# A change to a kernel

A Trainium2 kernel in raw Bass. Each change is traced through the code before it is run; then its result is given, and at the end why.

## The inputs

From the reference program:

~~~python
D_MODEL = 1024
BATCH = 1
SEQ = 256
DEPTH = 2
CTX_LEN = 256
GRID_W = 64
HEAD_DIM = 64
N_GROUPS = 4
GROUP_W = D_MODEL // N_GROUPS
MIX_W = N_GROUPS * GROUP_W
HEADS_PER_GROUP = GROUP_W // HEAD_DIM
CHUNK = 128
DIFF_D = HEAD_DIM // 2
NA_ROWS = 8
NA_COLS = 16
NA_QCOLS = 16
NA_KCOLS = 32
N_EXPERTS = 16
EXPERT_FF = D_MODEL
CAPACITY_FACTOR = 2
ROPE_BASE = 10000.0
EPS = 1e-6
DIFF_Q_BLOCK = 128
A_END = 2 * GROUP_W
B_END = A_END + GROUP_W
C_END = B_END + 3 * GROUP_W
IN_W = C_END + 3 * GROUP_W
N_MIXERS = 2
N_LRU_LAYERS = (DEPTH + 1) // 2
N_POOL_LAYERS = DEPTH // 2
D_FF = 11 * D_MODEL // 4
D_RNN = 5 * D_MODEL // 4
LRU_HEADS = 16
LRU_HEAD_DIM = D_RNN // LRU_HEADS
CONV_WIDTH = 4
LRU_C = 8.0
POOL_WINDOWS = (2, 4, 8, 16)
POOL_GROUPS = len(POOL_WINDOWS)
POOL_GROUP_DIM = D_MODEL // POOL_GROUPS
PLE_DIM = 256
RMS_EPS = 1e-6
_drawn_inputs = setup_inputs
def setup_inputs(seed=0):
    out = dict(first_inputs(seed))
    for name, value in second_inputs(seed + 1).items():
        if name != "x":
            out[name + "_2"] = value
    return out
def setup_inputs(seed=0):
    import zlib
    import numpy as np
    out = dict(_drawn_inputs(seed))
    spreads = {}
    factors = {'norm1_g': 5.895,
     'norm2_g': 5.801,
     'head_out_g': 4.436,
     'sgu_b': 199.858,
     'diff_qn_g': 8.0,
     'diff_kn_g': 8.0,
     'diff_lambda': 3.467,
     'na_qn_g': 8.0,
     'na_kn_g': 8.0,
     'na_rpb': 8.0,
     'lru_conv_b_2': 167.872,
     'lru_b_a_2': 200.0,
     'lru_b_x_2': 200.0,
     'pool_b_2': 56.217,
     'ple_norm_2': 194.432,
     'ffn1_norm_2': 8.0,
     'mix_norm_2': 5.462,
     'lru_w_a_2': 41.592,
     'lru_w_x_2': 23.392,
     'lru_a_param_2': 37.936,
     'pool_scale_2': 6.268,
     'ffn2_norm_2': 8.0,
     'lru_w_in_2': 8.0,
     'lru_conv_w_2': 8.0,
     'lru_w_out_2': 8.0,
     'ple_w_gate_2': 2.841}
    for name, (base, spread) in spreads.items():
        noise = np.random.default_rng([zlib.crc32(name.encode()), seed]).standard_normal(out[name].shape)
        drawn = base * np.exp(spread * noise) if base else spread * noise
        out[name] = jnp.asarray(drawn.astype(out[name].dtype))
    for name, factor in factors.items():
        out[name] = (out[name] * factor).astype(out[name].dtype)
    return out
~~~

## The kernel

This version passes the check below. Parts that the changes do not touch are left out, as marked.

~~~python
from contextlib import ExitStack
import math
import numpy as np
import concourse.bass as bass
from concourse import mybir
F32 = mybir.dt.float32
F32R = mybir.dt.float32r
BF16 = mybir.dt.bfloat16
ALU = mybir.AluOpType
ACT = mybir.ActivationFunctionType
AX = mybir.AxisListType.X
P = 128
D = 1024
KT = D // P
N = 256
# ... lines 16 to 18 left out
HEADS, HEAD = 4, 64
GROUP = HEADS * HEAD
# ... lines 21 to 47 left out
CONST = {"ident": P, "slot_row": CAP, "slot_col": 1, "band_c": P // DIFF, "band_d": P // HEAD, "cos": 4 * DIFF, "sin": 4 * DIFF}
# ... lines 49 to 53 left out
    for key, width in parts.items():
# ... lines 55 to 85 left out
def before(name, layer):
    return COUNTS[name] * layer
# ... lines 88 to 100 left out
def build(nc, dram, out_t):
    ctx = ExitStack()
    with ctx:
# ... lines 104 to 106 left out
        def sem(name):
            if name not in sems:
                sems[name] = ctx.enter_context(nc.semaphore(name))
            return sems[name]
# ... lines 111 to 130 left out
        mean_w = bass.AP(mean_col[:, :].tensor, mean_col[:, :].offset, [list(mean_col[:, :].ap[0]), [0, P]])
# ... lines 132 to 135 left out
        ps = ctx.enter_context(nc.psum_tensor("ps", [P, 8, 512], F32))
        def part(lo, hi):
# ... lines 138 to 146 stand in the diff
        fourier_in = part(12288, 13312).rearrange("p (c f) -> p c f", c=2)
        w_t = part(12288, 13312).rearrange("p (b k f) -> p b k f", b=2, k=4)
# ... lines 149 to 161 left out
        def biases(q, h):
            at = rel_bias[:, q, h, :]
            none = 2048 + columns(ATT, "no_bias").start
            return bass.AP(at.tensor, at.offset, [list(at.ap[0]), [none - N * (HEADS * q + h), 2], [1, N]])
        y_sq = att[:, columns(ATT, "cos_n").start:columns(ATT, "sin_n").stop]
# ... lines 167 to 208 left out
        ident = const[:, columns(CONST, "ident")]
# ... lines 210 to 246 left out
        chunk_at = {}
        loads, halved = [], []
        def stream(key, *chunks):
            chunk_at[key] = len(loads)
            for dmas, floats in chunks:
                loads.append(dmas)
                halved.append(floats)
        PLAIN, HALVED = (1, 0), (1, SLOT)
        for l in range(LAYERS):
            if l == 0:
                stream(("ada", 0), *[PLAIN] * 4)
            stream(("w_in", l), HALVED, HALVED, HALVED, (2, SLOT), (1, KT * GROUP))
            if l == 0:
                for step in range(1, 5):
                    stream(("ada", step), *[PLAIN] * 4)
            stream(("w_out", l), HALVED, HALVED)
# ... lines 263 to 284 left out
        parts_of = [2 if n >= chunk_at["ffn", 0] and f else 1 for n, f in enumerate(halved)]
        for l in range(LAYERS):
            for c in range(2):
                parts_of[chunk_at["w_in", l] + c] = 2
        parts_of[chunk_at["w_out", 1] + 1] = 2
# ... lines 290 to 302 stand in the diff
                slot_free.append(0)
                rest_free.append(0)
# ... lines 305 to 307 left out
            slot_of.append(slots[0])
            rest_of.append(slots[-1])
            slot_free.append(last_user.get(slots[0], -1) + 1)
            rest_free.append(last_user.get(slots[-1], -1) + 1)
# ... lines 312 to 318 left out
        def loaded(eng, n, j=0):
            if n in home_of:
                eng.wait_ge(sem("homes_loaded"), 16 * sum(len(a) for a in HOME_PIECES))
                return
# ... lines 323 to 337 stand in the diff
                dve.tensor_tensor(rest, slot(n)[:, at], lead, ALU.subtract).then_inc(sem("chunk_halved"), 1)
        def units(l):
# ... lines 340 to 344 left out
        def _(sp):
            loaded = sem("setup_loaded")
            sp.dma_start(cond_in[:, :, :], dram["cond_t"]).then_inc(loaded, 16)
            sp.dma_start(x_res[:, :, :], dram["tokens"]).then_inc(loaded, 16)
            sp.dma_start(vec1[:, :, :], dram["vec1"]).then_inc(loaded, 16)
            sp.dma_start(const[:, :], dram["const"]).then_inc(loaded, 16)
# ... lines 351 to 358 left out
            def tables(n):
# ... lines 360 to 362 left out
                loaded_tables.append(n)
# ... lines 364 to 368 left out
            def head_tables(l):
                if l > 0:
                    sp.wait_ge(sem("qk_ready"), 2 + before("qk_ready", l - 1))
                    sp.wait_ge(sem("sgu_done"), 1 + before("sgu_done", l - 1))
# ... lines 373 to 475 left out
        def _(pool):
            for l in range(LAYERS):
                if l == 0:
                    pool.wait_ge(sem("setup_loaded"), 16 * 4)
                pool.wait_ge(sem("qk_t_act"), 1 + before("qk_t_act", l))
                pool.wait_ge(sem("qk_t_dve"), 1 + before("qk_t_dve", l))
# ... lines 482 to 492 left out
                pool.wait_ge(sem("qk_t_act"), 3 + before("qk_t_act", l))
                pool.wait_ge(sem("qk_t_dve"), 3 + before("qk_t_dve", l))
# ... lines 495 to 541 left out
        def lead(act, d, gain):
            act.activation(h_lead[:, d, :], x_res[:, d, 0:N], ACT.Copy, scale=gain(d)).then_inc(sem("norm_led"), 1)
        def rest(dve, i, d, gain):
            dve.wait_ge(sem("norm_led"), KT * sum(in_halves(j) for j in range(i)) + d + 1)
# ... lines 546 to 637 left out
        def norm_tile(eng, i, k):
            eng.wait_ge(sem("norm_halved"), KT * sum(in_halves(j) for j in range(i)) + k + 1)
        SC = GROUP // P
# ... lines 641 to 650 left out
        def _(pe):
# ... lines 652 to 662 left out
            def stay_busy(bank, times):
                one = zeros[:, :]
                four = bass.AP(one.tensor, one.offset, [list(one.ap[0]), [0, 4], list(one.ap[1])])
                for _ in range(times):
                    pe.matmul(ps[:, bank, :], one, four, start=True, stop=True, skip_group_check=True)
# ... lines 668 to 674 stand in the diff
            def wide(bank, w, lo, both, start, stop):
                release(pe.matmul(ps[:, bank, :], w[0][:, lo:lo + P], both, start=start, stop=False, skip_group_check=True))
                return pe.matmul(ps[:, bank, 0:N], w[1][:, lo:lo + P], both[:, 0:N], start=False, stop=stop, skip_group_check=True)
            def chunk(n):
                loaded(pe, n)
            def ada_group(step):
                ada_products(step)
                ada_turn(step)
            def ada_products(step, pieces=range(KT // 2)):
                n = chunk_at["ada", step]
                if 0 in pieces:
                    pe.wait_ge(sem("cond_ready"), 2)
                    pe.wait_ge(sem("ada_mod"), step + 1)
                for k in (2 * i + half for i in pieces for half in range(2)):
                    if k % 2 == 0:
                        chunk(n + k // 2)
                    for j in range(4):
                        at = 2048 * (k % 2) + 512 * j
                        mm = pe.matmul(ps[32 * j:32 * j + 32, 7, :], cond[:, k, :], slot(n + k // 2)[:, at:at + 512],
                                       start=k == 0, stop=k == KT - 1)
                        if k == 0 and j == 0:
                            release(mm)
                    if k % 2:
                        mm.then_inc(weights_used, 1)
# ... lines 699 to 709 left out
            def first_ada_turn(half):
                pe.wait_ge(sem("ada_rows"), half + 1)
                for b in range(2):
                    own = slice(256 * half + P * b, 256 * half + P * b + P)
                    mm = pe.transpose(ps[:, 6, own], ada_rows[:, own], ident)
                mm.then_inc(sem("ada_turned"), 1)
            def ada_turn(step):
                pe.wait_ge(sem("ada_rows"), step + 2)
                for b in range(4):
                    mm = pe.transpose(ps[:, 7, P * b:P * b + P], ada_rows[:, P * b:P * b + P], ident)
                mm.then_inc(sem("ada_turned"), 1)
            def projection(l):
# ... lines 722 to 762 left out
                while j < len(jobs):
# ... lines 764 to 769 left out
                    for k in range(KT):
                        if t == 0 and k * parts_of[base + c] % KT == 0:
                            halved_chunk(base + c, k * parts_of[base + c] // KT)
# ... lines 773 to 779 left out
                    if c not in [a[0] for a in jobs[j:]]:
                        owed[0] += 1
# ... lines 782 to 813 stand in the diff
                pe.wait_ge(sem("rows_loaded"), 32 + before("rows_loaded", l))
                for h in range(HEADS):
                    v = gated[:, 0:tiles, GROUP + HEAD * h:GROUP + HEAD * h + HEAD]
# ... lines 817 to 819 left out
            def turn_qk(l, which):
                src = (qk_c, qk_d)[which]
                if which == 0:
                    for engine in ("act", "dve"):
                        pe.wait_ge(sem(f"proj_read_{engine}"), sum(j[4] == engine for j in proj_jobs(l)) + before(f"proj_read_{engine}", l))
                pe.wait_ge(sem("qk_ready"), which + 1 + before("qk_ready", l))
                for b in range(4):
                    for t in range(4 if l == 0 or b >= 2 else 2):
                        mm = pe.transpose(ps[:, b, P * t:P * t + P], src[:, t, P * b:P * b + P], ident)
# ... lines 829 to 831 left out
            def attention_c(l):
                todo = units(l)
                pe.wait_ge(sem("qk_t_act"), 2 + before("qk_t_act", l))
                pe.wait_ge(sem("qk_t_dve"), 2 + before("qk_t_dve", l))
                def scores(u):
                    q, h = todo[u]
# ... lines 838 to 845 stand in the diff
                                  qk_t[:, 2 + (2 * h + m) // 4, lo:lo + width], start=True, stop=True)\
# ... lines 847 to 868 stand in the diff
                    for j in range(tiles):
                        mm = pe.matmul(ps[:, 7, at:at + HEAD], w_t[:, u % 2, j, :],
                                       vals[:, lo // P + j, HEAD * h:HEAD * h + HEAD], start=j == 0, stop=j == tiles - 1)
                    mm.then_inc(sem("c_pv"), 1)
            def attention_d(l):
                todo = units(l)
                pe.wait_ge(sem("qk_t_act"), 4 + before("qk_t_act", l))
                pe.wait_ge(sem("qk_t_dve"), 4 + before("qk_t_dve", l))
# ... lines 877 to 887 left out
                def turn(u):
# ... lines 889 to 891 left out
                    for j in range(keys(todo[u][0])[1] // P):
                        mm = pe.transpose(ps[:, 4 + u % 2, P * j:P * j + P], expo[:, u % 4, P * j:P * j + P], ident)
                    mm.then_inc(sem("d_turned"), 1)
                turn(0)
                for u, (q, h) in enumerate(todo):
                    if u + 2 < len(todo):
                        scores(u + 2)
                    if l == 0 and u in ADA_UNITS:
                        i = ADA_UNITS.index(u)
                        ada_products(3 + i // 4, (i % 4,))
                    if l == 0 and u in (6, 13):
                        ada_turn(3 if u == 6 else 4)
# ... lines 904 to 915 left out
            def merge(l):
                tiles = 4 if l == 0 else 2
                width = P * tiles
                if l:
                    stay_busy(5, 5)
                for k in range(KT):
                    if k % 2 == 0:
                        if k and (l or k == 6):
                            stay_busy(5, (0, 2, 3, 4)[k // 2] if l else 6)
# ... lines 925 to 929 left out
                    for t in range(tiles):
                        mm = pe.transpose(ps[:, Y_BANKS[k], P * t:P * t + P], ycat[:, t, P * k:P * k + P], ident)
                    mm.then_inc(sem("y_turned"), 1)
                def mix_product(d, k):
                    at = 512 * k + P * (d % 4)
                    mm = exact(ps[:, MIX_BANKS[d], 0:width], half_cols(halves(chunk_at["w_out", l] + d // 4), at, at + P),
# ... lines 936 to 938 left out
                n = chunk_at["w_out", l]
# ... lines 940 to 944 left out
                for d in range(2, KT):
                    if d >= 6:
                        pe.wait_ge(sem("mix_added"), d - 5 + before("mix_added", l))
                    for k in range(KT):
                        if d == 4 and k * parts_of[n + 1] % KT == 0:
                            halved_chunk(n + 1, k * parts_of[n + 1] // KT)
# ... lines 951 to 954 left out
                        spread_shift(l)
                    if d == 5:
# ... lines 957 to 962 stand in the diff
                mm.then_inc(sem("logits"), 1)
            def spread_shift(l):
                pe.wait_ge(sem("logits"), 2 + before("logits", l))
                for s in range(2 if l == 0 else 1):
                    col = ident[0:2, s:s + 1]
                    row = bass.AP(col.tensor, col.offset, [list(col.ap[0]), [0, P]])
                    pe.matmul(ps[:, 7, EXPERTS * s:EXPERTS * s + EXPERTS], row, shift_rows, start=True, stop=True)
            def token_logits(l, batch):
# ... lines 971 to 976 left out
                if batch:
                    mm.then_inc(sem("logits"), 1)
            def sum_logits(l):
                pe.wait_ge(sem("logits"), 4 + before("logits", l))
# ... lines 981 to 983 left out
                mm.then_inc(sem("logits"), 1)
            def turn_tokens(l, j):
                half, t, bank = tokens_of(l, j)
                for k in range(4):
                    mm = pe.transpose(ps[:, bank, P * k:P * k + P], scaled_x(l, 4 * half + k)[:, P * t:P * t + P], ident)
                mm.then_inc(sem("h_turned"), 1)
            def token_means(l):
# ... lines 991 to 993 left out
                for t in range(4 if l == 0 else 2):
                    own, out = slice(P * t, P * t + P), ps[:, 7, 64 + t:65 + t]
# ... lines 996 to 1029 left out
            def gather_half(l, half):
# ... lines 1031 to 1037 left out
                for b in range(banks):
# ... lines 1039 to 1053 left out
                    if l == half == s == 0 and pair == 3:
                        pe.wait_ge(sem("ada_mod"), 7)
# ... lines 1056 to 1373 left out
            stay_busy(5, 38)
            pe.wait_ge(sem("setup_loaded"), 16 * 4)
            for l in range(LAYERS):
                norm_pe(pe, release, 2 * l)
                if l == 0:
                    first_ada_products(0, 0)
                    stay_busy(5, 6)
                    first_ada_products(0, 1)
                    stay_busy(5, 2)
                    first_ada_turn(0)
                    stay_busy(5, 9)
                else:
                    stay_busy(6, 4)
                projection(l)
                if l == 0:
                    pe.wait_ge(sem("tables_loaded"), 16 * 4)
# ... lines 1390 to 1398 stand in the diff
                pe.wait_ge(sem("c_out"), (4 if l == 0 else 2) + before("c_out", l))
                if l == 0:
                    ada_group(2)
# ... lines 1402 to 1415 left out
            stay_busy(7, 3)
            for j, d in enumerate(PLE_ORDER):
                pe.wait_ge(sem("norm_squares"), KT * LAST_NORM + j + 1)
                mm = pe.matmul(ps[:, mean_bank(LAST_NORM), 0:N], mean_w, squares(LAST_NORM)[:, d, :], start=j == 0, stop=j == KT - 1)
                if j == 4:
                    stay_busy(7, 4)
            mm.then_inc(sem("norm_mean"), 1)
        @block.scalar
        def _(act):
# ... lines 1425 to 1429 left out
            def ada_group(step):
                act.wait_ge(weights_used, chunk_at["ada", step] + 4)
                act.activation(ada_rows, ps[:, 7, :], ACT.Copy).then_inc(sem("ada_rows"), 1)
            def first_ada(half):
                act.wait_ge(weights_used, chunk_at["ada", 0] + 2 * half + 2)
                own = slice(256 * half, 256 * half + 256)
                act.activation(ada_rows[:, own], ps[:, 7, own], ACT.Copy).then_inc(sem("ada_rows"), 1)
            def projection(l, chunks, tiles=range(4)):
                for j, (c, t, lo, width, engine) in enumerate(proj_jobs(l)):
# ... lines 1439 to 1443 left out
                    elif c < 2:
                        ins = act.activation((qk_c, qk_d)[c][:, t, lo:lo + width], ps[:, j % 6, 0:width], ACT.Copy)
                    else:
                        tokens = 2 * N if l == 0 else N
                        ins = act.activation(fourier_in[:, t, 0:tokens], ps[:, j % 6, 0:tokens], ACT.Copy)
# ... lines 1449 to 1452 left out
            def qk_stats(l):
# ... lines 1454 to 1460 left out
                halve_lead(act, chunk_at["w_in", l] + 4)
# ... lines 1462 to 1464 left out
                for w in range(2):
                    act.activation(dst[:, :, w, :], src[:, :, 1 - w, :], ACT.Copy).then_inc(sem("c_swapped"), 1)
            def gate_stats(l):
# ... lines 1468 to 1470 left out
                act.activation(sq_v[:, 0:GROUP * tiles].rearrange("p (t f) -> p t f", t=tiles),
                               gated[:, 0:tiles, GROUP:2 * GROUP], ACT.Square).then_inc(sem("mix_squares"), 1)
                act.wait_ge(sem("mix_sums"), 3 + before("mix_sums", l))
                mix_std(96, 96 + 4 * tiles, HEAD)
# ... lines 1475 to 1484 stand in the diff
                    width = 512 if l == 0 or b >= 2 else N
                    act.activation(qk_t[:, b, 0:width], ps[:, b, 0:width], ACT.Copy).then_inc(sem("qk_t_act"), 1)
            def attention_c(l):
                todo = units(l)
                def softmax(u):
# ... lines 1490 to 1499 stand in the diff
                    softmax(u)
                for u, (q, h) in enumerate(todo):
# ... lines 1502 to 1504 left out
                        act.wait_ge(sem("c_pv"), u - 1 + before("c_pv", l))
                    act.activation(w_t[:, u % 2, 0:width // P, :].rearrange("p k f -> p (k f)"), ps[:, 6, 0:width],
# ... lines 1507 to 1512 stand in the diff
                    width = keys(todo[u][0])[1]
                    act.wait_ge(sem("d_max"), u + 1 + before("d_max", l))
                    if todo[u][0] < 2:
                        act.activation(expo[:, u % 4, :], expo[:, u % 4, :], ACT.Exp, bias=d_max[:, u:u + 1], scale=-1.0,
# ... lines 1517 to 1520 left out
                    act.activation(expo[:, u % 4, 0:width], ps[:, u % 3, 0:width], ACT.Exp, bias=d_max[:, u:u + 1],
                                   accum_out=d_den[:, u:u + 1]).then_inc(sem("d_exp"), 1)
                softmax(0)
                for u in range(len(todo)):
                    if l == 0 and u in (5, 12):
                        ada_group(3 if u == 5 else 4)
# ... lines 1527 to 1530 left out
                    if l == 0 and u == len(todo) // 2:
                        halve_lead(act, chunk_at["w_out", l])
# ... lines 1533 to 1538 left out
                    act.activation(w_t[:, u % 2, 0:width // P, :].rearrange("p k f -> p (k f)"), ps[:, 4 + u % 2, 0:width],
                                   ACT.Copy).then_inc(sem("d_wt"), 1)
            def y_squares(l, piece):
# ... lines 1542 to 1545 left out
                if piece == 0:
                    act.wait_ge(sem("sgu_done"), 1 + before("sgu_done", l))
                    act.wait_ge(sem("fourier_read"), tiles // 2 + before("fourier_read", l))
# ... lines 1549 to 1552 left out
                act.activation(y_sq[:, 0:tiles * heads * HEAD].rearrange("p (t f) -> p t f", t=tiles),
                               ycat[:, 0:tiles, lo:lo + heads * HEAD], ACT.Square).then_inc(sem("y_squares"), 1)
# ... lines 1555 to 1566 left out
            def route(l):
# ... lines 1568 to 1573 left out
                act.activation(logit[:, 0:EXPERTS * tiles], logit[:, 0:EXPERTS * tiles], ACT.Exp).then_inc(sem("logits_exp"), 1)
# ... lines 1575 to 1592 left out
            def experts(l):
# ... lines 1594 to 1596 left out
                for e in range(EXPERTS):
# ... lines 1598 to 1603 left out
                    if e == 0:
                        for s in range(streams):
                            act.wait_ge(sem("spread"), s + 1 + before("spread", l))
                            act.activation(aff_bc, ps[:, 4:8, 0:N], ACT.Copy).then_inc(sem("aff_copied"), 1)
# ... lines 1608 to 1618 left out
            def ffn_evict(i, c):
# ... lines 1620 to 1623 left out
                act.activation(gates, ps[:, bank:bank + 2, N:2 * N], ACT.Copy).then_inc(sem("ffn_products_rest"), 1)
# ... lines 1625 to 1627 left out
                act.activation(hidden, ps[:, up:up + 2, N:2 * N], ACT.Copy).then_inc(sem("ffn_products_rest"), 1)
# ... lines 1629 to 1631 left out
                act.activation(hid[:, 2 * c:2 * c + 2, 0:N], hidden, ACT.Copy).then_inc(sem("ffn_led"), 1)
# ... lines 1633 to 1636 left out
            def down_rest(i, d):
                if not narrow(i, d):
                    act.wait_ge(sem("ffn_summed"), KT * i + d + 1)
                    act.activation(down_f[:, d % 2, :], ps[:, d, N:2 * N], ACT.Copy).then_inc(sem("ffn_down_rest"), 1)
# ... lines 1641 to 1664 left out
            def lru():
# ... lines 1666 to 1681 left out
                for o in range(RT):
                    act.activation(l_a[:, o, :], l_r[:, o, :], ACT.Exp, scale=lru_s[5][:, o:o + 1]).then_inc(sem("lru_a"), 1)
# ... lines 1684 to 1695 left out
                for o in range(RT):
                    act.wait_ge(sem("lru_out"), o + 1)
                    act.activation(y_lead[:, o, :], l_gate[:, o, :], ACT.Copy).then_inc(sem("lru_led"), 1)
# ... lines 1699 to 1706 left out
            def pool_gains():
                n, gain = chunk_at["pool", 0], norm_gain("mix_norm", 1)
                loaded(act, n)
                for k in range(KT):
                    w = slot(n)[:, GROUP * k:GROUP * k + GROUP]
                    act.activation(w, w, ACT.Copy, scale=gain(k)).then_inc(sem("pool_gained"), 1)
# ... lines 1713 to 1784 left out
            for l in range(LAYERS):
# ... lines 1786 to 1789 left out
                if l == 0:
                    act.activation(exp_table, eps_col[:, 0:1], ACT.Sqrt)
                    halve_lead(act, n, 0)
# ... lines 1793 to 1795 left out
                    halve_lead(act, n, 1)
# ... lines 1797 to 1799 left out
                    halve_lead(act, n + 1)
                    first_lead(act, 1, 1)
                    projection(l, (0,))
                    halve_lead(act, n + 2)
                    projection(l, (1,))
                else:
                    norm_act_by_stream(act, 2, rstd, 0)
                    halve_lead(act, n, 1)
# ... lines 1808 to 1810 left out
                    halve_lead(act, n + 1)
                    norm_in_lead(act, 2, shift, (1,))
                    projection(l, (0, 1), range(2))
                    halve_lead(act, n + 2)
                    projection(l, (0, 1), range(2, 4))
                halve_lead(act, n + 3)
                if l == 0:
                    act.wait_ge(sem("setup_made"), SETUP["lru_abs"])
                    act.activation(lru_s[1][:, :], lru_s[0][:, :], ACT.Exp, scale=-1.0).then_inc(sem("lam_exp"), 1)
                act.wait_ge(sem("lam_sum"), l + 1)
                act.activation(lam_sum, lam_sum, ACT.Exp).then_inc(sem("lam_exp"), 1)
                qk_stats(l)
                projection(l, (2,))
                gate_stats(l)
                projection(l, (4,))
# ... lines 1826 to 1833 stand in the diff
                if l == 0:
                    ada_group(2)
                attention_d(l)
# ... lines 1837 to 1848 left out
                halve_lead(act, chunk_at["w_out", l] + 1)
# ... lines 1850 to 1852 left out
                if l == 0:
                    halve_lead(act, chunk_at["w_in", 1], 0)
            n, gain, start = chunk_at["ffn", 0], norm_gain("ffn1_norm", 0), LAST_GROUP + before("moe_added", 1)
            halve_lead(act, n, 0)
            for d in range(KT):
                act.wait_ge(sem("moe_added"), start + d + 1)
                lead(act, d, gain)
                if d == 1:
                    halve_lead(act, n, 1)
            for d in range(KT):
                square(act, 2 * LAYERS, d)
            halve_lead(act, n + 1)
# ... lines 1865 to 1875 left out
        def _(dve):
# ... lines 1877 to 1886 left out
            def ada_group(step):
                l, i = divmod(step, 3)
                dve.wait_ge(sem("ada_turned"), step + 2)
                turned = ps[:, 7, :].rearrange("p (b j s) -> p j b s", b=4, j=4)[:, :, :, 0:2]
                bias = vec1[:, l, 16 * i:16 * i + 16].rearrange("p (j b) -> p j b", b=4)
                dst = mod[:, l, 16 * i:16 * i + 16, :].rearrange("p (j b) s -> p j b s", b=4)
                for s in range(2):
                    ins = dve.tensor_tensor(dst[:, :, :, s], turned[:, :, :, s], bias, ALU.add)
                    if s == 0:
                        link(ins)
                ins.then_inc(sem("ada_mod"), 1)
                dve.wait_ge(sem("ada_mod"), step + 2)
            def first_ada(half):
# ... lines 1900 to 1910 left out
                ins.then_inc(sem("ada_mod"), 1)
                dve.wait_ge(sem("ada_mod"), half + 1)
# ... lines 1913 to 1950 left out
            def qk_norms(l):
# ... lines 1952 to 1961 left out
                halve_rest(dve, chunk_at["w_in", l] + 4)
                dve.wait_ge(sem("c_swapped"), 2 + before("c_swapped", l))
                sw = swapped.rearrange("p (t f) -> p t f", t=4)
                for t in range(4):
                    for src, table in ((qk_c[:, t, :], rope_cos), (sw[:, t, :], rope_sin)):
                        v = src.rearrange("p (w g d) -> p w g d", w=2, d=DIFF)
                        ins = dve.tensor_tensor(v, v, bc_mid(table[:, t, :, :], 8), ALU.mult)
# ... lines 1969 to 1978 left out
            def gate_norm(l):
                tiles = 4 if l == 0 else 2
                group_sums(l, 2, sq_v[:, 0:GROUP * tiles], 96, 4 * tiles, HEAD)
                dve.wait_ge(sem("mix_std"), 3 + before("mix_std", l))
                link(dve.reciprocal(mix_ss[:, 96:96 + 4 * tiles], mix_ss[:, 96:96 + 4 * tiles]))
                for t in range(tiles):
                    v = gated[:, t, GROUP:2 * GROUP].rearrange("p (g d) -> p g d", d=HEAD)
                    ins = dve.tensor_tensor(v, v, bc(mix_ss[:, 96 + 4 * t:100 + 4 * t], HEAD), ALU.mult)
                ins.then_inc(sem("v_normed"), 1)
            def spatial_gating(l):
# ... lines 1989 to 1992 left out
                for h in range(HEADS):
                    cols = slice(HEAD * h, HEAD * h + HEAD)
                    mixed = ps[:, 4 + h // 2, N * (h % 2):N * (h % 2) + HEAD * tiles].rearrange("p (t c) -> p t c", t=tiles)
# ... lines 1996 to 2006 stand in the diff
                    width = 512 if l == 0 or b >= 2 else N
                    dve.tensor_copy(qk_t[:, b, 0:width], ps[:, b, 0:width]).then_inc(sem("qk_t_dve"), 1)
            def attention_c(l):
# ... lines 2010 to 2017 left out
                def read_out(q):
# ... lines 2019 to 2021 left out
                    y, out = (a.rearrange("p (h d) -> p h d", d=HEAD) for a in (ycat[:, q, 2 * GROUP:3 * GROUP], ps[:, 7, 0:GROUP]))
                    dve.tensor_tensor(y, out, bc(den, HEAD), ALU.mult).then_inc(sem("c_out"), 1)
                def weights(u):
                    width = keys(todo[u][0])[1]
                    den = c_den[:, 2 * u:2 * u + 2]
# ... lines 2027 to 2039 stand in the diff
                    if u + 3 < len(todo):
# ... lines 2041 to 2046 stand in the diff
                def maximum(u):
                    width = keys(todo[u][0])[1]
                    dve.wait_ge(sem("d_scores"), u + 1 + before("d_scores", l))
                    if todo[u][0] < 2:
# ... lines 2051 to 2055 left out
                        dve.tensor_tensor_reduce(expo[:, u % 4, :].rearrange("p (a n) -> p a n", a=2),
# ... lines 2057 to 2061 left out
                def scale_out(u):
                    q, h = todo[u]
                    dve.wait_ge(sem("d_pv"), u + 1 + before("d_pv", l))
                    dve.tensor_scalar(ycat[:, q, 3 * GROUP + HEAD * h:3 * GROUP + HEAD * h + HEAD],
# ... lines 2066 to 2068 left out
                for u in range(len(todo)):
                    if l == 0 and u in (7, 14):
                        ada_group(3 if u == 7 else 4)
# ... lines 2072 to 2075 left out
                    if l == 0 and u == len(todo) // 2:
                        halve_rest(dve, chunk_at["w_out", l])
# ... lines 2078 to 2134 left out
            def route(l):
# ... lines 2136 to 2148 left out
                dve.wait_ge(sem("logits"), 3 + before("logits", l))
                dve.tensor_copy(logit_parts[:, 0:P * tiles], ps[:, 0, 0:P * tiles]).then_inc(sem("logits"), 1)
# ... lines 2151 to 2153 left out
                dve.wait_ge(sem("logits"), 5 + before("logits", l))
# ... lines 2155 to 2492 left out
            for l in range(LAYERS):
                n = chunk_at["w_in", l]
                if l == 0:
                    shift = mod[:, 0, 0:KT, :]
                    halve_rest(dve, n, 0)
# ... lines 2498 to 2505 left out
                    halve_rest(dve, n, 1)
# ... lines 2507 to 2512 left out
                    halve_rest(dve, n + 1)
# ... lines 2514 to 2520 left out
                halve_rest(dve, n + 2)
                halve_rest(dve, n + 3)
# ... lines 2523 to 2525 left out
                lam_value(l)
                read_qk_t(l, 0)
# ... lines 2528 to 2540 stand in the diff
                    y_norm(l, 0)
                    y_sums(l, 3)
# ... lines 2543 to 2556 left out
                if l == 0:
                    halve_rest(dve, chunk_at["w_in", 1], 0)
            n, gain = chunk_at["ffn", 0], norm_gain("ffn1_norm", 0)
            moe_add(1, 3, range(4))
            halve_rest(dve, n, 0)
# ... lines 2562 to 2566 left out
            halve_rest(dve, n, 1)
# ... lines 2568 to 2571 left out
            halve_rest(dve, n + 1)
# ... lines 2573 to 2636 left out
    both = [np.concatenate([feat(a[n + "_2"][l]) for l in range(LAYERS)], 1)
            for n in ("ffn1_norm", "mix_norm", "ffn2_norm", "ple_norm")]
# ... lines 2639 to 2681 left out
        both = [krows(w, 0, 2).reshape(P, -1) for w in (a["ple_w_proj_2"][l], a["p_2"][l, 0].T)]
# ... lines 2683 to 2736 left out
~~~

## The check

Each version is built for the chip and then run in the instruction-level simulator with its race detector on. The run must end, and the outputs must be finite and agree with the reference within bounds. A version can fail by a data race, a semaphore race, a deadlock, NaN or inf, wrong values, a read of memory that it has not written, or a refusal by the build. The simulator fills memory that was never written with NaN and refuses most reads of bytes that still belong to an earlier tile.

## Change 1, to the kernel above

~~~diff
--- before.py
+++ after.py
@@ -138,9 +138,19 @@
             return arena[:, lo:hi]
         ycat = part(0, 4096).rearrange("p (t f) -> p t f", t=4)
         gated = part(4096, 6144).rearrange("p (t f) -> p t f", t=4)
-        uv = part(4096, 6144).rearrange("p (t c w f) -> p t c w f", t=4, c=2, w=2)
         qk_c = part(6144, 8192).rearrange("p (t f) -> p t f", t=4)
         expo = part(4096, 7168).rearrange("p (b f) -> p b f", b=6)
+        def uv_flat(l):
+            return part(4096, 6144).rearrange("p (t f) -> p t f", t=4) if l == 0 else \
+                part(2048, 3072).rearrange("p (t f) -> p t f", t=2)
+        def uv(l):
+            return uv_flat(l).rearrange("p t (c w f) -> p t c w f", c=2, w=2)
+        def uv_bank(l, t):
+            return t if l == 0 else 6 + t
+        def fourier_bank(l, s):
+            return 7 if l else 6 + s
+        def weights_at(u):
+            return 2 * ((u + 2) % 3)
         q_band = part(7168, 8192).rearrange("p (b f) -> p b f", b=8)
         qk_d = part(8192, 10240).rearrange("p (t f) -> p t f", t=4)
         vals = part(10240, 12288).rearrange("p (t f) -> p t f", t=4)
@@ -290,13 +300,15 @@
         for l in range(LAYERS):
             for c in range(3, 6):
                 parts_of[expert_chunk(l, EXPERTS - 1) + c] = 2
+        steps_of = list(parts_of)
+        steps_of[chunk_at["w_out", 1]] = 4
         home_of = {chunk_at["experts", 1] + 7 + i: i for i in range(len(HOME_PIECES))}
         slot_of, rest_of = [], []
         slot_free, rest_free = [], []
         halved_before = []
         last_user, at = {}, 0
         for n, floats in enumerate(halved):
-            halved_before.append(sum(p for f, p in zip(halved[:n], parts_of) if f > 0))
+            halved_before.append(sum(p for f, p in zip(halved[:n], steps_of) if f > 0))
             if n in home_of:
                 slot_of.append(None)
                 rest_of.append(None)
@@ -323,15 +335,15 @@
             same = [m for m in range(n + 1) if slot_of[m] == slot_of[n] and j < parts_of[m]]
             eng.wait_ge(slot_loaded[slot_of[n]][j], 16 * sum(loads[m] for m in same))
         def piece(n, j):
-            return slice(halved[n] * j // parts_of[n], halved[n] * (j + 1) // parts_of[n])
+            return slice(halved[n] * j // steps_of[n], halved[n] * (j + 1) // steps_of[n])
         def halve_lead(act, n, j=None):
-            for i in range(parts_of[n]) if j is None else (j,):
-                loaded(act, n, i)
+            for i in range(steps_of[n]) if j is None else (j,):
+                loaded(act, n, i * parts_of[n] // steps_of[n])
                 act.wait_ge(weights_used, rest_free[n])
                 at = piece(n, i)
                 act.activation(halves(n)[0][:, at], slot(n)[:, at], ACT.Copy).then_inc(sem("chunk_lead"), 1)
         def halve_rest(dve, n, j=None):
-            for i in range(parts_of[n]) if j is None else (j,):
+            for i in range(steps_of[n]) if j is None else (j,):
                 dve.wait_ge(sem("chunk_lead"), halved_before[n] + i + 1)
                 at = piece(n, i)
                 lead, rest = (a[:, at] for a in halves(n))
@@ -668,7 +680,7 @@
             def h_tile(k):
                 return h_lead[:, k, :], h_rest[:, k, :]
             def halved_chunk(n, j=None):
-                pe.wait_ge(sem("chunk_halved"), halved_before[n] + (parts_of[n] if j is None else j + 1))
+                pe.wait_ge(sem("chunk_halved"), halved_before[n] + (steps_of[n] if j is None else j + 1))
             def halved_for(n, k, tiles):
                 if k in (0, tiles // 2):
                     halved_chunk(n, k and 1)
@@ -782,32 +794,30 @@
             def fourier_channels(l):
                 pe.wait_ge(sem("cs_loaded"), 16 + before("cs_loaded", l))
                 tiles = 4 if l == 0 else 2
-                pe.wait_ge(sem("qk_t_act"), 2 + before("qk_t_act", l))
-                pe.wait_ge(sem("qk_t_dve"), 2 + before("qk_t_dve", l))
+                if l == 0:
+                    pe.wait_ge(sem("qk_t_act"), 2 + before("qk_t_act", l))
+                    pe.wait_ge(sem("qk_t_dve"), 2 + before("qk_t_dve", l))
                 cs = att[:, columns(ATT, "cs_d")]
                 for t in range(tiles):
                     for c in range(SC):
-                        mm = pe.matmul(ps[:, t, 2 * P * c:2 * P * c + 2 * P], fourier_in[:, c, P * t:P * t + P], cs,
+                        mm = pe.matmul(ps[:, uv_bank(l, t), 2 * P * c:2 * P * c + 2 * P], fourier_in[:, c, P * t:P * t + P], cs,
                                        start=True, stop=True)
                     mm.then_inc(sem("fourier_uv"), 1)
-            def fourier_tokens(l):
-                if l:
-                    stay_busy(7, 26)
+            def fourier_tokens(l, s):
                 pe.wait_ge(sem("att_loaded"), 16 + before("att_loaded", l))
                 cos_n = att[:, columns(ATT, "cos_n")].rearrange("p (a n) -> p a n", a=2)
                 sin_n = att[:, columns(ATT, "sin_n")].rearrange("p (a n) -> p a n", a=2)
-                for s in range(2 if l == 0 else 1):
-                    if s == 0:
-                        pe.wait_ge(sem("sgu_done"), 1 + before("sgu_done", l))
-                    for nt in range(2):
-                        pe.wait_ge(sem("uv_ready"), 2 * s + 2 + before("uv_ready", l))
-                        step = 0
-                        for a in range(2):
-                            for w, table in enumerate((cos_n, sin_n)):
-                                mm = pe.matmul(ps[:, 4 + s, N * nt:N * nt + N], table[:, a, P * nt:P * nt + P],
-                                               uv[:, 2 * s + a, :, w, :], start=step == 0, stop=step == 3)
-                                step += 1
-                        mm.then_inc(sem("fourier_done"), 1)
+                pe.wait_ge(sem("uv_ready"), 2 * s + 2 + before("uv_ready", l))
+                if l == 0 and s:
+                    pe.wait_ge(sem("ada_mod"), 3)
+                for nt in range(2):
+                    step = 0
+                    for a in range(2):
+                        for w, table in enumerate((cos_n, sin_n)):
+                            mm = pe.matmul(ps[:, fourier_bank(l, s), N * nt:N * nt + N], table[:, a, P * nt:P * nt + P],
+                                           uv(l)[:, 2 * s + a, :, w, :], start=step == 0, stop=step == 3)
+                            step += 1
+                    mm.then_inc(sem("fourier_done"), 1)
             def spatial_gating(l):
                 tiles = 4 if l == 0 else 2
                 pe.wait_ge(sem("v_normed"), 1 + before("v_normed", l))
@@ -838,8 +848,10 @@
                     lo, width = keys(q)
                     if u >= 3:
                         pe.wait_ge(sem("c_exp"), 2 * (u - 2) + before("c_exp", l))
+                    if u == 1 and l == 0:
+                        pe.wait_ge(sem("uv_ready"), 4)
                     if u == 2:
-                        pe.wait_ge(sem("fourier_read"), (2 if l == 0 else 1) + before("fourier_read", l))
+                        pe.wait_ge(sem("sgu_done"), 1 + before("sgu_done", l))
                     pe.wait_ge(sem("c_bands"), u + 1 + before("c_bands", l))
                     for m in range(2):
                         pe.matmul(ps[:, 2 * (u % 3) + m, 0:width], q_band[:, 2 * (u % 4) + m, :],
@@ -847,22 +859,26 @@
                             .then_inc(sem("c_scores"), 1)
                 for u in range(3):
                     scores(u)
-                stay_busy(6, 5)
                 shift_logits(l)
+                fourier_tokens(l, 1 - l)
                 for u, (q, h) in enumerate(todo):
                     lo, width = keys(q)
                     tiles = width // P
                     pe.wait_ge(sem("c_weights"), u + 1 + before("c_weights", l))
+                    if u == 0:
+                        pe.wait_ge(sem("logits"), 2 + before("logits", l))
                     if u >= 1:
                         pe.wait_ge(sem("c_wt"), u + before("c_wt", l))
                     for j in range(tiles):
-                        mm = pe.transpose(ps[:, 6, P * j:P * j + P], expo[:, 2 * (u % 3), P * j:P * j + P], ident)
+                        mm = pe.transpose(ps[:, 6, P * j:P * j + P], expo[:, weights_at(u), P * j:P * j + P], ident)
                     mm.then_inc(sem("c_turned"), 1)
                     if u + 3 < len(todo):
                         scores(u + 3)
                     else:
                         stay_busy(2 * (u % 3), 3)
                     pe.wait_ge(sem("c_wt"), u + 1 + before("c_wt", l))
+                    if u == 0:
+                        pe.wait_ge(sem("fourier_read"), (2 if l == 0 else 1) + before("fourier_read", l))
                     if h == 0 and q >= 1:
                         pe.wait_ge(sem("c_out"), q + before("c_out", l))
                     at = HEAD * h
@@ -957,6 +973,8 @@
                         token_logits(l, 0)
             def shift_logits(l):
                 pe.wait_ge(sem("ada_mod"), 3 if l == 0 else 6)
+                if l == 0:
+                    pe.wait_ge(sem("fourier_read"), 1)
                 for k in range(KT):
                     mm = pe.matmul(ps[0:2, 6, 0:EXPERTS], mod[:, l, 3 * KT + k, 0:2], router_sb[:, l, k, 0:EXPERTS],
                                    start=k == 0, stop=k == KT - 1)
@@ -1390,9 +1408,11 @@
                 turn_qk(l, 0)
                 spatial_gating(l)
                 if l == 0:
-                    ada_group(1)
+                    ada_products(1)
                 fourier_channels(l)
-                fourier_tokens(l)
+                if l == 0:
+                    ada_turn(1)
+                    fourier_tokens(l, 0)
                 attention_c(l)
                 pe.wait_ge(sem("c_exp"), 2 * len(units(l)) + before("c_exp", l))
                 turn_qk(l, 1)
@@ -1475,10 +1495,9 @@
             def read_fourier_uv(l):
                 for t in range(4 if l == 0 else 2):
                     act.wait_ge(sem("fourier_uv"), t + 1 + before("fourier_uv", l))
-                    if t == 0:
-                        act.wait_ge(sem("sgu_done"), 1 + before("sgu_done", l))
-                    act.activation(uv_flat[:, t, :], ps[:, t, :], ACT.Copy).then_inc(sem("uv_ready"), 1)
-            uv_flat = part(4096, 6144).rearrange("p (t f) -> p t f", t=4)
+                    if t == 0 and l == 0:
+                        act.wait_ge(sem("sgu_done"), 1)
+                    act.activation(uv_flat(l)[:, t, :], ps[:, uv_bank(l, t), :], ACT.Copy).then_inc(sem("uv_ready"), 1)
             def read_qk_t(l, which):
                 for b in (0, 2):
                     act.wait_ge(sem("qk_turned"), 4 * which + b + 1 + before("qk_turned", l))
@@ -1490,10 +1509,14 @@
                     width = keys(todo[u][0])[1]
                     if u >= 3:
                         act.wait_ge(sem("c_turned"), u - 2 + before("c_turned", l))
+                    if u == 1:
+                        act.wait_ge(sem("sgu_done"), 1 + before("sgu_done", l))
+                    if u == 2 and l == 0:
+                        act.wait_ge(sem("fourier_done"), 4)
                     for m in range(2):
                         i = 2 * u + m
                         act.wait_ge(sem("c_max"), i + 1 + before("c_max", l))
-                        act.activation(expo[:, 2 * (u % 3) + m, 0:width], ps[:, 2 * (u % 3) + m, 0:width], ACT.Exp,
+                        act.activation(expo[:, weights_at(u) + m, 0:width], ps[:, 2 * (u % 3) + m, 0:width], ACT.Exp,
                                        bias=c_max[:, i:i + 1], accum_out=c_den[:, i:i + 1]).then_inc(sem("c_exp"), 1)
                 act.wait_ge(sem("qk_turned"), 4 + before("qk_turned", l))
                 for u in range(3):
@@ -1507,6 +1530,8 @@
                                    ACT.Copy).then_inc(sem("c_wt"), 1)
                     if u + 3 < len(todo):
                         softmax(u + 3)
+                    if l and u + 4 >= len(todo):
+                        halve_lead(act, chunk_at["w_out", l], u + 4 - len(todo))
             def attention_d(l):
                 todo = units(l)
                 def softmax(u):
@@ -1826,8 +1851,6 @@
                 read_qk_t(l, 0)
                 if l == 0:
                     ada_group(1)
-                else:
-                    halve_lead(act, chunk_at["w_out", l])
                 read_fourier_uv(l)
                 attention_c(l)
                 read_qk_t(l, 1)
@@ -1996,11 +2019,10 @@
                     ins = dve.scalar_tensor_tensor(ycat[:, 0:tiles, cols], mixed, b[:, h:h + 1], gated[:, 0:tiles, cols],
                                                    ALU.add, ALU.mult)
                 ins.then_inc(sem("sgu_done"), 1)
-            def read_fourier(l):
-                for s in range(2 if l == 0 else 1):
-                    dve.wait_ge(sem("fourier_done"), 2 * s + 2 + before("fourier_done", l))
-                    dve.tensor_copy(ycat[:, 2 * s:2 * s + 2, GROUP:2 * GROUP],
-                                    ps[:, 4 + s, :].rearrange("p (t f) -> p t f", t=2)).then_inc(sem("fourier_read"), 1)
+            def read_fourier(l, s):
+                dve.wait_ge(sem("fourier_done"), 2 * s + 2 + before("fourier_done", l))
+                dve.tensor_copy(ycat[:, 2 * s:2 * s + 2, GROUP:2 * GROUP],
+                                ps[:, fourier_bank(l, s), :].rearrange("p (t f) -> p t f", t=2)).then_inc(sem("fourier_read"), 1)
             def read_qk_t(l, which):
                 for b in (1, 3):
                     dve.wait_ge(sem("qk_turned"), 4 * which + b + 1 + before("qk_turned", l))
@@ -2027,13 +2049,14 @@
                     dve.wait_ge(sem("c_exp"), 2 * u + 2 + before("c_exp", l))
                     link(dve.reciprocal(den[:, 1:2], den[:, 1:2]))
                     link(dve.scalar_tensor_tensor(den[:, 1:2], den[:, 1:2], neg_lam, den[:, 0:1], ALU.mult, ALU.mult))
-                    e0, e1 = (expo[:, 2 * (u % 3) + m, 0:width] for m in range(2))
+                    e0, e1 = (expo[:, weights_at(u) + m, 0:width] for m in range(2))
                     dve.scalar_tensor_tensor(e0, e1, den[:, 1:2], e0, ALU.mult, ALU.add).then_inc(sem("c_weights"), 1)
                 for u in range(3):
                     maxima(u)
                 dve.wait_ge(sem("logits"), 1 + before("logits", l))
                 dve.tensor_copy(shift_rows, ps[0:2, 6, 0:EXPERTS]).then_inc(sem("logits"), 1)
                 weights(0)
+                read_fourier(l, 1 - l)
                 for u, (q, h) in enumerate(todo):
                     if u + 1 < len(todo):
                         weights(u + 1)
@@ -2041,6 +2064,9 @@
                         maxima(u + 3)
                     if h == 0 and q > 0:
                         read_out(q - 1)
+                if l:
+                    for j in range(3):
+                        halve_rest(dve, chunk_at["w_out", l], j)
                 read_out(todo[-1][0])
             def attention_d(l):
                 todo = units(l)
@@ -2528,13 +2554,13 @@
                 spatial_gating(l)
                 if l == 0:
                     ada_group(1)
-                else:
-                    halve_rest(dve, chunk_at["w_out", l])
-                read_fourier(l)
+                    read_fourier(l, 0)
                 attention_c(l)
                 read_qk_t(l, 1)
                 if l == 0:
                     ada_group(2)
+                else:
+                    halve_rest(dve, chunk_at["w_out", l], 3)
                 attention_d(l)
                 gains(l, 1)
                 if l:
~~~

### Trace

1. Hunks in order.
- Views: `uv` and `uv_flat` depend on the layer (l=0: arena 4096..6144; l=1: 2048..3072). `uv_bank` is t, or 6+t at l=1. `fourier_bank` is 6+s, or 7 at l=1. `weights_at` rotates the expo slots.
- `steps_of`: the first `w_out` chunk of layer 1 is halved in 4 steps. `halved_before`, `piece`, `halve_lead`, `halve_rest` and `halved_chunk` follow it.
- PE `fourier_channels`: the qk_t waits stay only for l=0, and banks are remapped. `fourier_tokens(l, s)`: the sgu_done wait goes, and an ada_mod wait is added for s=1.
- PE `attention_c`: uv_ready wait at u=1 (l=0), sgu_done at u=2, then `shift_logits`, then `fourier_tokens(l, 1 - l)`. The loop gains logits and fourier_read waits at u=0.
- `shift_logits`: fourier_read wait, l=0 only. PE main: `ada_turn(1)` moves after the channels.
- ACT: sgu_done in `read_fourier_uv` only for l=0. Softmax gets waits at u=1 and u=2. `w_out` leads move into the unit loop.
- DVE: `read_fourier(l, s)` is split, and `w_out` rests move.

2. Expo slots. `weights_at(0)`=4 (6144..7168), `weights_at(1)`=0 (4096..5120), `weights_at(2)`=2 (5120..6144), and u=3 returns to 4. Slot 4 covers half of `qk_c`. ACT waits `qk_turned` 4 before softmax(0), so the transposes have read it. Softmax(3) waits c_turned 1, the transpose of unit 0. The write, the DVE combine and the transpose all use `weights_at(u)`.

3. Layer 0: do softmax(1) and softmax(2) overwrite live uv? Softmax(1) covers uv t=0,1, read by `fourier_tokens(0,0)`. It needs c_max 4, hence scores(1), issued after those matmuls on PE; the Trainium skill's TensorE page says matmuls start and complete in program order. The `sgu_done` wait covers gated. Softmax(2) covers t=2,3 and waits fourier_done 4, the last token matmul of s=1. Both close.

4. Layer 0 banks. Channels write 0..3 after qk_t_act 2 and qk_t_dve 2. Scores(0) on banks 0,1 follow uv_ready 2 from `fourier_tokens(0,0)`. Scores(1) on 2,3 follow `uv_ready` 4. Scores(2) on 4,5 follow sgu_done. Bank 6: the s=0 result is read by DVE, fourier_read reaches 1, and shift_logits waits for 1. Transpose 0 waits logits 2, which DVE posts after copying shift_rows. Bank 7: ada rows, then `ada_turn(1)` after ada_rows 3, then ada_mod 3 before s=1, then fourier_read 2 before the first pv matmul. Every reuse has its wait.

5. Layer 0 deadlock? ACT posts ada_rows 3 and then four uv_ready. DVE does ada_group(1), then `read_fourier(0,0)` on fourier_done 2, before attention_c. PE posts those two before waiting fourier_read 1. DVE's weights(0) needs c_exp 2 from softmax(0), which does not depend on s=1. Softmax(2) waits fourier_done 4, which needs uv_ready 4 and ada_mod 3, both posted by then. No cycle.

6. `w_out` halving at l=1. There are 8 units; ACT runs steps 0..3 at u=4..7. `i * parts_of // steps_of` is 0 for all four. DVE takes steps 0..2 before its last read_out, waiting for ACT's u=6 step; that needs c_turned 7 and c_pv 5. Unit 4 needs c_out 1, and DVE's u=4 trip supplies it. DVE takes step 3 later. `halved_before` counts 4 for later chunks, and chunk_lead stays in chunk order. A plain `halved_chunk(n)` waits for all four. The PE lines just after `n = chunk_at["w_out", l]` in merge are left out.

7. Layer 1 uv storage. 2048..3072 is ycat tile 2, while ycat at l=1 uses tiles 0,1. DVE work up to gate_norm precedes v_normed, which PE awaits in spatial_gating before the channels. Other arena aliases are in lines left out. uv shape: 1024 floats as t=2 by 512, split c=2, w=2, f=128, matching the matmul operand.

8. Layer 1 semaphores: before("fourier_done",1)=4, so read_fourier waits 6 and PE adds 2. fourier_read is awaited at 1+2=3. before("uv_ready",1)=4, so the token matmul waits 6. These agree.

9. Removed qk_t waits at l=1: channels now write banks 6 and 7, untouched by turn_qk (banks 0..3), and `turn_qk` waited for all proj_read counts, so fourier_in is complete. The waits return at the head of attention_c for scores on banks 0..3. That removal holds.

10. Layer 1, bank 6. Channels t=0 write `ps[:, 6, 0:512]`, 256 columns for each c. ACT reads it: `act.activation(uv_flat(l)[:, t, :], ps[:, uv_bank(l, t), :], ACT.Copy)`, then uv_ready goes 4 to 5. The next PE write to bank 6 is `pe.matmul(ps[0:2, 6, 0:EXPERTS], ...)` in shift_logits. Which wait on PE between them proves ACT's read finished?
- attention_c head: qk_t_act 2+before and qk_t_dve 2+before. ACT posts these in `read_qk_t(l, 0)`, ahead of `read_fourier_uv(l)`, so they say nothing about the uv copy.
- scores(0): c_bands 1+before. Scores(1): the `uv_ready` wait is under `u == 1 and l == 0`, so it is skipped. Scores(2): sgu_done, a DVE increment after reading banks 4,5. c_exp is waited only from u=3, in the loop after shift_logits.
- shift_logits: ada_mod 6, posted by DVE mod work; its `fourier_read` wait is under `l == 0`.
- `fourier_tokens(1, 0)` does wait uv_ready 6, but is called after `shift_logits(l)`.

11. Could c_bands carry the order? Pool's printed waits in layer 1 ahead of its left-out lines 482 to 492 are qk_t_act 1 and qk_t_dve 1 above before, again ahead of the uv copy on ACT. Could sgu_done? DVE's printed body posts it from the mixed product; lines 1989 to 1992 are left out. Neither printed path takes an increment made after ACT's bank 6 read.

12. Consequence: PE's matmul into partitions 0:2, columns 0:16 of bank 6 is unordered with ACT's read of all 128 partitions and 512 columns. The bytes overlap, and the first quadrant of the bank is shared. The Trainium skill's PSUM page says a TensorE write against a ScalarE read on one bank and quadrant at once raises a collision, and asks for a semaphore guard by bank. ACT may usually be early, since PE stops for sgu_done, but that is timing.

13. Remaining places at l=1. Bank 7: token matmuls follow uv_ready 6, and pv follows fourier_read 3. Transpose 0 in bank 6 follows logits 2+before. Softmax(1) over gated waits sgu_done. Attention_d reuses slots after PE's c transposes, through d_scores. These close.

14. Forecast: layer 0 holds and no deadlock appears. The one open place is layer 1's bank 6 between ACT's uv copy of t=0 and PE's shift_logits, where the printed waits give no order. A race detector should report it before any value check; only an unseen wait behind c_bands or sgu_done would save it.

Verdict before the run: it fails with a data race (chance of passing: 22 in 100).

### Result

The version failed with a data race.

~~~text
PsumBankConflict: PSUM bank conflict (core 0): PE WRITE(ps) and the earlier Activation READ(ps) both use PSUM bank 6, partitions 0-31, and nothing orders them: the earlier instruction is Activation instruction #331 and engine PE is only synchronized with Activation instructions through #330.
Prior Instruction I-12852 : ACT Activation wait:S[fourier_uv]>=5 out=[dt.float32@arena_set+2048:[[16384, 128], [1, 512]]] in=[dt.float32@ps_set+3072:[[4096, 128], [1, 512]], 0, 1, 0] func=ActivationFunctionType.Copy  update:S[uv_ready]++1
Current Instruction I-4373 :  PE Matmult wait:S[ada_mod]>=6 out=[dt.float32@ps_set+3072:[[4096, 2], [1, 16]]] in=[dt.float32@router_sb_set+128:[[256, 128], [1, 16]], dt.float32@mod_set+144:[[192, 128], [1, 2]]] start_tensor_calc=True stop_tensor_calc=False tile_size=(128, 32) tile_position=(0, 0) 
~~~

## Trying a fix

Step 10 found this fault. The earlier Activation #331, ending in `uv_ready`++1, is its layer 1 copy of bank 6; the current PE Matmult, with `ada_mod`>=6, is the `shift_logits` write. PE is synchronized only through Activation #330, so it needs that copy's increment.

~~~diff
--- before.py
+++ after.py
@@ -976,4 +976,6 @@
                 if l == 0:
                     pe.wait_ge(sem("fourier_read"), 1)
+                else:
+                    pe.wait_ge(sem("uv_ready"), 1 + before("uv_ready", l))
                 for k in range(KT):
                     mm = pe.matmul(ps[0:2, 6, 0:EXPERTS], mod[:, l, 3 * KT + k, 0:2], router_sb[:, l, k, 0:EXPERTS],
~~~

Layer 0 posts `uv_ready` four times, so layer 1 waits for 5, the increment of the bank 6 copy. ACT makes that copy before `attention_c`, and PE has issued its channel products by then, so no cycle arises. The increment to 6 is ordered after the one to 5 on ACT. The remaining risk is a hidden second fault: the new arena range for `uv`, or left-out lines that count the halving steps of `w_out`. Chance of passing: 83 in 100.

The patched version passed the check.

The run confirms that `uv_ready` 5 orders `shift_logits` after the bank 6 copy and that no hidden second fault stops the simulator; it was not run on a chip. The patch cures the fault with the exact count needed. It gives up only the overlap of layer 1's `shift_logits` products with that copy, and keeps every part of the change. The printed lines show no other place to mend.

## Why change 1 failed

A TensorE write to a PSUM bank needs a wait that is met only after another engine's last read of the same quadrants of that bank has finished. The increment may be that read's own, one on a later compute instruction of the same engine, or one of an engine that itself waited for the read. The rule is in the Trainium skill's PSUM page, which asks for a semaphore guard by bank and quadrant, or more simply by bank, and says that the colliding read mostly gets wrong data.

Before the change the channels used `ps[:, t, :]`, never bank 6, and `fourier_tokens` waited for `uv_ready` before `attention_c`.

On a chip the run could end with that error and wrong data whenever the two overlap (not run); the other waits make that a matter of timing.

The trace in hindsight. The forecast was right, by the true cause. Step 10 decided it: the `l == 0` guard on the `uv_ready` wait in `scores`, and the call order `shift_logits` before `fourier_tokens`. Step 12 named the same pair, bank and quadrant. One detail of step 10 is wrong: ACT posts only `qk_t_act`; `qk_t_dve` is posted by DVE in its own `read_qk_t(l, 0)`. That increment does not follow ACT's uv copy either, so the conclusion stands.

Steps 6, 7, 10 and 11 leaned partly on left-out lines. The result settles the doubt of step 11: neither `c_bands` nor `sgu_done` orders PE after the copy. The patched version passing bears out, in the simulator, the closings of steps 3 to 5, 8, 9 and 13.

To carry over. When a change moves a matmul's output to another PSUM bank in one layer only, find the next TensorE write to that bank in that layer and check that a wait before it can be met only after the read has finished, by the read's own increment or one ordered after it, not by one the same engine posted earlier or by a wait guarded for another layer.
